# A change to a kernel

A Trainium2 kernel in Tile. Each change is traced through the code before it is run; then its result is given, and at the end why.

## The inputs

From the reference program:

~~~python
D_MODEL = 2048
BATCH = 1
SEQ = 256
DEPTH = 2
N_A = DEPTH // 2
N_B = DEPTH - N_A
A_QK_DIM = 128
A_V_DIM = 2 * A_QK_DIM
A_HEADS = D_MODEL // A_V_DIM
A_WIDTH = A_HEADS * A_V_DIM
B_HEAD_DIM = 128
B_HEADS = D_MODEL // B_HEAD_DIM
B_WIDTH = B_HEADS * B_HEAD_DIM
BLOCK = 128
NEG = -1e30
EPS = 1e-5
DN_ALPHA = (2.0 * DEPTH) ** 0.25
DN_BETA = (8.0 * DEPTH) ** -0.25
DEPTH_2 = 1
GRID_W = 64
CTX_LEN = 256
N_MIXERS = 2
S5_GROUP = 16
S5_GROUPS = D_MODEL // S5_GROUP
S5_STATE = 64
S5_DT_MIN = 0.001
S5_DT_MAX = 0.1
HG_HEADS = 16
HG_DK = D_MODEL // HG_HEADS
HG_DV = D_MODEL // HG_HEADS
HG_CHUNK = 32
MLP_HIDDEN = 4 * D_MODEL
NORM_EPS = 1e-6
_drawn_inputs = setup_inputs
def setup_inputs(seed=0):
    out = dict(first_inputs(seed))
    for name, value in second_inputs(seed + 1).items():
        if name != "x":
            out[name + "_2"] = value
    return out
def setup_inputs(seed=0):
    import zlib
    import numpy as np
    out = dict(_drawn_inputs(seed))
    spreads = {}
    factors = {'b_mod': 5.731,
     'a_lam_q1': 7.892,
     'a_lam_k1': 8.0,
     'a_lam_q2': 8.0,
     'a_lam_k2': 6.597,
     'a_subln_g': 25.873,
     'kv_b_mod': 8.0,
     'ctx_2': 83.456,
     'c_ctx_2': 158.848,
     'norm_mix_pre_2': 3.799,
     'norm_mix_post_2': 4.011,
     'norm_mlp_pre_2': 3.584,
     'norm_mlp_post_2': 4.133,
     's5_a_re_2': 200.0,
     's5_a_im_2': 3.732,
     's5_log_dt_2': 4.764,
     's5_b_re_2': 4.348,
     's5_b_im_2': 4.294,
     's5_c_re_2': 4.315,
     's5_c_im_2': 4.269}
    for name, (base, spread) in spreads.items():
        noise = np.random.default_rng([zlib.crc32(name.encode()), seed]).standard_normal(out[name].shape)
        drawn = base * np.exp(spread * noise) if base else spread * noise
        out[name] = __import__('jax').numpy.asarray(drawn.astype(out[name].dtype))
    for name, factor in factors.items():
        out[name] = (out[name] * factor).astype(out[name].dtype)
    return out
~~~

## The kernel

This version passes the check below. Parts that the changes do not touch are left out, as marked.

~~~python
import itertools
import math
import numpy as np
import concourse.bass as bass
import concourse.tile as tile
from concourse import mybir
from concourse.masks import make_identity
F32 = mybir.dt.float32
F32R = mybir.dt.float32r
I32 = mybir.dt.int32
AF = mybir.ActivationFunctionType
ALU = mybir.AluOpType
AX = mybir.AxisListType
PSUM = bass.MemoryType.PSUM
DRAM = bass.MemoryType.DRAM
ADD, SUB, MUL, MAX, MIN = ALU.add, ALU.subtract, ALU.mult, ALU.max, ALU.min
T = 256
KT = 16
# ... lines 19 to 22 left out
RMS_EPS = 1e-6
# ... lines 24 to 31 left out
VEC = {}
for _i, _n in enumerate(
    ["c", "c2", "cc"] + [f"bm0_{s}" for s in range(3)] + [f"bm1_{s}" for s in range(3)]
    + [f"bkv_{s}" for s in range(2)] + [f"bm2_{s}" for s in range(6)]
# ... lines 36 to 43 stand in the diff
def bc(ap, n):
    return bass.AP(tensor=ap.tensor, offset=ap.offset, ap=[list(d) for d in ap.ap] + [[0, n]])
class K:
    def __init__(self, tc, I, O):
        self.tc, self.nc, self.I, self.O = tc, tc.nc, I, O
# ... lines 49 to 54 left out
    def _split(self):
# ... lines 56 to 59 left out
        for i in range(2):
            raw = self.raw.tile([128, 1024], F32, name=f"w{j}_{i}", tag="raw")
            nc.sync.dma_start(raw, self.items[j][:, i * 1024:i * 1024 + 1024])
            h = self.hl.tile([128, 8, 128], F32R, name=f"wh{j}_{i}", tag="H")
            l = self.hl.tile([128, 8, 128], F32R, name=f"wl{j}_{i}", tag="L")
# ... lines 65 to 67 left out
            H.append(h)
            L.append(l)
# ... lines 70 to 73 left out
    def weights(self):
        self.prefetch(1 + self.ahead)
        self.bg()
# ... lines 77 to 80 left out
    def mm_t(self, a):
        H, L = self.weights()
        ps = self.pj.tile([128, T], F32, name="pj", tag="pj")
        for kt in range(KT):
            h, l = H[kt // 8][:, kt % 8], L[kt // 8][:, kt % 8]
            aH, aL = a(kt)
            self.nc.tensor.matmul(ps, h, aH, start=kt == 0, stop=False)
            self.nc.tensor.matmul(ps, h, aL, start=False, stop=False)
            self.nc.tensor.matmul(ps, l, aH, start=False, stop=kt == KT - 1)
        return ps
    def mm_n(self, a, half):
        H, L = self.weights()
        if half == 0:
            self.vps = self.pj.tile([128, 2, T], F32, name="pjv", tag="pj")
        ps = self.vps
        for i in range(2):
            s = slice(i * 128, i * 128 + 128)
            for k in range(8):
                aH, aL = a(8 * half + k)
                h = H[k // 4].rearrange("p a c -> p (a c)")[:, (k % 4) * T:(k % 4 + 1) * T]
                l = L[k // 4].rearrange("p a c -> p (a c)")[:, (k % 4) * T:(k % 4 + 1) * T]
# ... lines 102 to 106 left out
    def gemv(self, w, width, seg, c, outs, biases):
        nc = self.nc
        nv = len(outs)
        eng = yield
        for half in range(2):
            c0 = seg * 2048 + half * 1024
            g = acc = None
            npe = 0
            for ch in range(8):
                raw = []
                for i in range(2):
                    raw.append(self.rg.tile([128, 1024], F32, name="graw", tag="graw"))
# ... lines 119 to 164 left out
    def policy(self, *engines):
        self.pol = itertools.cycle(engines)
    def bg(self, n=1, eng=None):
        for _ in range(n):
            e = eng or next(self.pol)
            if e and self.bgq:
                try:
                    self.bgq[0][1].send(e)
                except StopIteration:
                    self.bgq.pop(0)
# ... lines 175 to 183 left out
        for _ in range(3):
# ... lines 185 to 196 left out
    def spread1(self, col, name="rb"):
        return self.spread(col[:, None, :], name)[:, 0]
    def colsum(self, ps, src, first, last, cols=None):
        cols = self.ones if cols is None else cols
        n = cols.shape[-1]
        for i in range(2):
            self.nc.tensor.matmul(ps[:, i, 0:n], src[:, i * 128:i * 128 + 128], cols,
                                  start=first and i == 0, stop=last and i == 1)
    def rstd(self, ps, scale, eps):
        v = self.sm.tile([128, 2], F32, name="var", tag="sm")
        self.nc.vector.tensor_scalar(v, ps, scale, eps, op0=MUL, op1=ADD)
        return self.rsqrt(v)
    def tmp(self, name="t"):
        return self.t1.tile([128, T], F32, name=name, tag="t1")
# ... lines 211 to 222 left out
    def affine_split(self, src, S, B, dst, pre=None):
        nc = self.nc
        for j in range(KT):
            u = self.tmp("u")
            nc.scalar.activation(u, src(j), AF.Identity, scale=S[:, j:j + 1], bias=B[:, j:j + 1])
            aH, aL = dst(j)
            nc.scalar.copy(aH, u)
            nc.vector.tensor_sub(aL, u, aH)
    def pair(self, name):
# ... lines 232 to 263 left out
    def s5_compact(self):
# ... lines 265 to 282 left out
        nc.scalar.activation(s2, r, AF.Sin, scale=0.5)
# ... lines 284 to 291 left out
        ta, tb, t2, t3 = sc4
# ... lines 293 to 326 left out
        pw = self.act.tile([128, 6, 128, 4], F32, name="pw", tag="act")
        cur, nxt = l4, (s[7], s[8])
        for lev in range(6):
# ... lines 330 to 344 left out
    def s5_inputs_table(self, W):
# ... lines 346 to 353 left out
        def load(hb):
            q = hb % 2
            nc.sync.dma_start(bs[q], self.I["s5b"][:, 8 * hb:8 * hb + 8])
            nc.sync.dma_start(ls[q], self.d_l[:, hb, 0:64].rearrange("p (i n s) -> p i n s", i=2, s=4))
# ... lines 358 to 381 left out
    def s5_outputs_table(self, W):
# ... lines 383 to 386 left out
        cs, ls = [], []
# ... lines 388 to 393 left out
        def load(hb):
            q = hb % 2
            nc.sync.dma_start(cs[q], self.I["s5c"][:, 8 * hb:8 * hb + 8])
            nc.sync.dma_start(ls[q], self.d_l[:, hb, 64:128].rearrange("p (i n s) -> p i n s", i=2, s=4))
# ... lines 398 to 402 left out
        for hb in range(16):
# ... lines 404 to 418 left out
            for i in range(4):
                for ri in range(2):
                    for g in range(2):
                        for d in range(2):
                            rows = slice(64 * d, 64 * d + 64)
# ... lines 424 to 442 left out
    def to_chunks(self, us, Ub, U, uc):
        nc = self.nc
        for s in range(2):
            o1 = self.m.tile([64, 8, 4, 16], F32, name="o1", tag="m")
            for tau in range(4):
                nc.tensor.transpose(o1[:, :, 3 - tau], us[s].rearrange("p (c t) -> p t c", t=4)[:, tau], self.idn)
            for q in range(2):
                nc.scalar.copy(uc[q][:, :, s], o1[:, 4 * q:4 * q + 4].rearrange("p g t h -> p g (t h)"))
        o2 = self.m.tile([128, 8, 64], F32, name="o2", tag="m")
        for g in range(8):
            nc.tensor.transpose(o2[:, g], uc[g // 4][:, g % 4].rearrange("p s x -> p (s x)"), self.idn[:64, :64])
        for s in range(2):
            rows = slice(64 * s, 64 * s + 64)
            nc.scalar.copy(Ub[rows, :, s], o2[rows])
        if U is not None:
            nc.scalar.copy(U, o2)
    def chunk_inputs(self, w, Ub, q, evac):
        nc = self.nc
        inc = [self.pj.tile([128, 8, 64], F32, name="inc", tag="pj") for _ in range(2)]
        for i in range(4):
            for ri in range(2):
                nc.tensor.matmul(inc[ri][:, 2 * i:2 * i + 2], w[:, i, ri], Ub[:, 4 * q + i], start=True, stop=True)
        for ri in range(2):
            evac(ri, inc[ri])
    def run(self):
        tc, I = self.tc, self.I
        from contextlib import ExitStack
        with ExitStack() as es:
            pool = lambda name, bufs, **kw: es.enter_context(tc.tile_pool(name=name, bufs=bufs, **kw))
# ... lines 472 to 477 left out
            self.d_pw = dp.tile([128, 6, 512], F32, name="d_pw")
            self.cp = pool("consts", 1)
            self.vt = pool("vecs", 1)
            self.sm = pool("small", 6)
            self.raw = pool("raw", 4)
            self.rg = pool("rg", 4)
            self.t1 = pool("t1", 6)
            self.ga = pool("ga", 1)
            self.sq = pool("sq", 2)
            self.pj = pool("pj", 3, space=PSUM)
# ... lines 488 to 492 left out
            self.x = xr.tile([128, KT, T], F32, name="xres")
            mod = lambda n: self.vt.tile([128, KT], F32, name=n)
            self.m0 = [mod(f"m0_{i}") for i in range(3)]
            self.m1 = [mod(f"m1_{i}") for i in range(3)]
# ... lines 497 to 499 left out
            w0, w1, wk, w2 = I["w_mod0"], I["w_mod1"], I["w_kvmod"], I["w_mod2"]
            for i in (1, 0, 2):
                self.bg_add(f"m0_{i}", self.gemv(w0, 6144, i, "c", [self.m0[i]], [f"bm0_{i}"]))
            for i in (1, 0):
                self.bg_add(f"mk_{i}", self.gemv(wk, 4096, i, "c", [self.mk[i]], [f"bkv_{i}"]))
            for i in (1, 0):
                self.bg_add(f"m1_{i}", self.gemv(w1, 6144, i, "c", [self.m1[i]], [f"bm1_{i}"]))
# ... lines 507 to 509 left out
            self.bg_add("m1_2", self.gemv(w1, 6144, 2, "c", [self.m1[2]], ["bm1_2"]))
            for i in (2, 4, 3, 5):
                self.bg_add(f"m2_{i}", self.gemv(w2, 12288, i, "c2", [self.m2[i]], [f"bm2_{i}"]))
            items = [I["a_v"][j - 32] if 32 <= j < 48 else I["a_in"][j] for j in self.a_order()]
            items += [I["a_out"][j] for j in range(16)]
            items += [I["kv_k"][j] for j in range(16)] + [I["kv_v"][j] for j in range(16)]
            items += [I["b_in"][h + 16 * i] for h in range(16) for i in range(2)]
            items += [I["b_out"][j] for j in range(16)]
            items += [I["glu"][j + 16 * i] for j in range(16) for i in range(2)]
            for q in range(4):
                items += [I["mlp_in"][q * 16 + j] for j in range(16)]
                items += [I["mlp_out"][q, j] for j in range(16)]
            self.stream_init(items)
            with tc.tile_pool(name="act0", bufs=3) as self.act:
                self.startup()
            with tc.tile_pool(name="act", bufs=5) as self.act:
# ... lines 526 to 532 stand in the diff
    def V(self, n):
        i = VEC[n] * KT
        return self.vecs[:, i:i + KT]
    def consts(self):
        nc, I = self.nc, self.I
        cp = self.cp
        self.vecs = cp.tile([128, NV * KT], F32, name="vecs")
        nc.sync.dma_start(self.vecs, I["vecs"])
        lam = cp.tile([128, 6], F32, name="lam")
        nc.sync.dma_start(lam, I["lam"])
        self.subg = cp.tile([128, 2], F32, name="subg")
        self.dcol = cp.tile([128, 64], F32, name="dcol")
        nc.sync.dma_start(self.dcol, I["s5d"])
        self.bf = cp.tile([16, 1], F32, name="bf")
        nc.sync.dma_start(self.bf, I["bf"])
        self.idn = cp.tile([128, 128], F32, name="idn")
        make_identity(nc, self.idn)
# ... lines 550 to 556 stand in the diff
        self.cz = {}
        th = cp.tile([128, 3 * KT], F32, name="cth")
        cs = cp.tile([128, 3 * KT], F32, name="csilu")
        nc.scalar.activation(th, self.vecs[:, 0:3 * KT], AF.Tanh, scale=0.5)
        nc.vector.scalar_tensor_tensor(cs, th, 1.0, self.vecs[:, 0:3 * KT], op0=ADD, op1=MUL)
        nc.vector.tensor_scalar(cs, cs, 0.5, None, op0=MUL)
        for i, n in enumerate(("c", "c2", "cc")):
            self.cv[n] = cs[:, i * KT:(i + 1) * KT]
        for n in ("c", "c2"):
            z = cp.tile([128, KT, 32], F32, name="cz" + n)
# ... lines 567 to 571 left out
        self.sel = cp.tile([128, 4, 2], F32, name="sel")
        nc.vector.tensor_copy(self.sel, self.idn.rearrange("p (q x) -> p q x", q=4)[:, :, 0:2])
        pr = cp.tile([128, 2], F32, name="lampr")
# ... lines 575 to 577 left out
        le = cp.tile([128, 2], F32, name="lame")
        nc.scalar.activation(le, lp, AF.Exp)
        self.nlam = cp.tile([128, 1], F32, name="nlam")
# ... lines 581 to 583 left out
        self.dm = cp.tile([128, 384], F32, name="dm")
        ji = self.sq.tile([128, 384], I32, name="ji", tag="sq")
# ... lines 586 to 594 left out
            for base in (16, 0, 32, 48):
                o += [base + 2 * h, base + 2 * h + 1]
        return o
    def startup(self):
# ... lines 599 to 605 stand in the diff
        self.bg_finish("m0_0")
    def layer0(self):
        nc, V = self.nc, self.V
        m0 = self.m0
        s1 = self.vt.tile([128, KT], F32, name="s1_0")
        nc.vector.tensor_scalar(s1, m0[1], 1.0, None, op0=ADD)
        self.prefetch(2)
        h_ = self.pair("h")
        self.affine_split(lambda j: self.x[:, j], s1, m0[0], h_)
        o1 = self.act.tile([128, 2, 8, T], F32R, name="o1", tag="act")
# ... lines 616 to 618 left out
        o_ = lambda kt: (oo[kt // 8][:, 0, kt % 8], oo[kt // 8][:, 1, kt % 8])
# ... lines 620 to 623 left out
        st = {}
        def scores(h, i):
# ... lines 626 to 634 left out
            mx = self.sm.tile([128, 2], F32, name="mx", tag="sm")
            nc.vector.tensor_reduce(mx, pp, axis=AX.X, op=MAX, negate=True)
            s = self.sm.tile([128, 2], F32, name="se", tag="sm")
            for c in range(2):
                nc.scalar.activation(pp[:, c], pp[:, c], AF.Exp, bias=mx[:, c:c + 1], accum_out=s[:, c:c + 1])
            r = self.sm.tile([128, 2], F32, name="sr", tag="sm")
# ... lines 641 to 645 left out
        def trans():
            ps = self.m.tile([128, 384], F32, name="tp", tag="m")
            nc.tensor.transpose(ps[:, 0:128], a[:, 0:128], self.idn)
            nc.tensor.transpose(ps[:, 128:256], a[:, 128:256], self.idn)
            nc.tensor.transpose(ps[:, 256:384], a[:, 256:384], self.idn)
            nc.scalar.copy(aT, ps)
        def pv():
            ps = self.m.tile([128, 2, T], F32, name="pv", tag="m")
            for e in range(2):
                es = slice(e * 128, e * 128 + 128)
# ... lines 656 to 659 left out
            for e in range(2):
                nc.scalar.activation(p[:, e], ps[:, e], AF.Square)
        def stats():
            ps = self.m.tile([128, 2, 1], F32, name="ss", tag="m")
            for e in range(2):
                self.colsum(ps, p[:, e], e == 0, e == 1)
            st["r"] = self.rstd(ps[:, :, 0], 1.0 / 256, LN_EPS)
# ... lines 667 to 669 left out
        def gate(h):
            rb = self.spread1(st["r"])
            for e in range(2):
                j = 2 * h + e
                f = self.tmp("of")
                nc.vector.tensor_mul(f, o[:, e], rb)
                aH, aL = o_(j)
# ... lines 677 to 683 stand in the diff
                self.flush(gen)
            if h >= 4 and oo[1] is None:
                oo[1] = self.act.tile([128, 2, 8, T], F32R, name="o2", tag="act")
                self.policy(*POL0)
# ... lines 688 to 708 left out
            for i in range(2):
                ps = self.mm_t(h_)
                t = self.tmp("tg")
                nc.scalar.activation(t, ps, AF.Tanh, scale=0.5)
                nc.vector.scalar_tensor_tensor(sg[:, i], t, 1.0, ps, op0=ADD, op1=MUL)
            prev = h
        trans()
        pv()
        stats()
        gate_s()
# ... lines 719 to 736 stand in the diff
        g, b = self.V(f"lg{ln}"), self.V(f"lb{ln}")
        if rms:
            mw = self.vt.tile([128, KT, 3], F32, name="mw")
# ... lines 740 to 747 left out
            v.tensor_reduce(ms, mq, axis=AX.X, op=ADD)
# ... lines 749 to 751 left out
        n = 3 if rms else 1
        p0 = self.m.tile([128, 2, 1], F32, name="p0", tag="m")
        kb = self.vt.tile([128, T], F32, name=f"kb{ln}")
        st = None
        for j in range(KT):
            ps = self.mm_t(o_)
            yg = self.tmp("yg")
            nc.scalar.mul(yg, ps, gate[:, j:j + 1])
            v.scalar_tensor_tensor(z[:, j], z[:, j], ALPHA, yg, op0=MUL, op1=ADD)
            if j < 8:
                self.colsum(p0, z[:, j], j == 0, j == 7)
            if j == 7:
                nm = self.sm.tile([128, 2], F32, name="nm", tag="sm")
                v.tensor_scalar(nm, p0[:, :, 0], -1.0 / 1024, None, op0=MUL)
                nc.scalar.copy(kb, self.spread1(nm))
                st = self.m.tile([128, 2, 2, 3], F32, name="st", tag="m")
            for i in ([j - 8, j] if j >= 8 else []):
                v.tensor_add(z[:, i], z[:, i], kb)
                sq = self.tmp("zsq")
                nc.scalar.activation(sq, z[:, i], AF.Square)
                first, last = i == 0, i == KT - 1
                self.colsum(st[:, 0], z[:, i], first, False, mw[:, i] if rms else None)
                self.colsum(st[:, 1], sq, False, last, mw[:, i, 0:2] if rms else None)
        tl = lambda name: self.sm.tile([128, 2], F32, name=name, tag="sm")
        mr = self.vt.tile([128, 2, 2], F32, name=f"mr{ln}")
        nm = mr[:, 0]
        v.tensor_scalar(nm, st[:, 0, :, 0], -1.0 / 2048, None, op0=MUL)
        q, var = tl("lq"), tl("lv")
        v.tensor_mul(q, nm, nm)
        v.scalar_tensor_tensor(var, st[:, 1, :, 0], 1.0 / 2048, q, op0=MUL, op1=SUB)
# ... lines 782 to 784 left out
        sp = self.spread(mr, "lnb")
        if rms:
            a, c = tl("ra"), tl("rc")
            v.scalar_tensor_tensor(a, st[:, 0, :, 1], 2.0, nm, op0=MUL, op1=MUL)
            v.scalar_tensor_tensor(c, q, ms[:, 0:1], a, op0=MUL, op1=ADD)
            v.tensor_add(c, c, st[:, 1, :, 1])
            v.scalar_tensor_tensor(a, nm, ms[:, 1:2], st[:, 0, :, 2], op0=MUL, op1=ADD)
            v.tensor_mul(c, c, r)
            v.scalar_tensor_tensor(c, a, 2.0, c, op0=MUL, op1=ADD)
            v.tensor_mul(c, c, r)
# ... lines 795 to 804 stand in the diff
        for i in (1, 0):
# ... lines 806 to 812 stand in the diff
        wzL = self.t1.tile([128, KT, 16], F32R, name="wzL", tag="t1")
        nc.scalar.copy(wzH, wz)
        nc.vector.tensor_sub(wzL, wz, wzH)
        zf = self.m.tile([16, T], F32, name="zf", tag="m")
        for kt in range(KT):
            aH, aL = k_(kt)
            nc.tensor.matmul(zf, wzH[:, kt], aH, start=kt == 0, stop=False)
            nc.tensor.matmul(zf, wzH[:, kt], aL, start=False, stop=False)
            nc.tensor.matmul(zf, wzL[:, kt], aH, start=False, stop=kt == KT - 1)
        for j in range(KT):
            nc.scalar.activation(z[:, j], z[:, j], AF.Identity, scale=V("lg0")[:, j:j + 1], bias=V("lb0")[:, j:j + 1])
        fz = self.t1.tile([16, T], F32, name="fz", tag="t1")
        fa = self.t1.tile([16, T], F32, name="fa", tag="t1")
        F = self.cp.tile([16, T], F32, name="F")
        nc.vector.tensor_scalar(fz, zf, self.bf[:, 0:1], None, op0=ADD)
        nc.scalar.activation(fa, fz, AF.Abs)
        nc.scalar.activation(fa, fa, AF.Tanh, scale=0.5)
# ... lines 830 to 833 left out
        nc.vector.tensor_tensor_scan(F, self.ones[:16].to_broadcast([16, T]), fa, 0.0, op0=MUL, op1=ADD)
        nid = self.cp.tile([16, 16], F32, name="nid")
        nc.vector.tensor_scalar(nid, self.idn[:16, :16], -1.0, None, op0=MUL)
        fp = self.m.tile([128, 2, 16], F32, name="fp", tag="m")
        for i in range(2):
            nc.tensor.transpose(fp[:, i], F[:, i * 128:i * 128 + 128], self.idn[:16, :16])
# ... lines 840 to 846 stand in the diff
            if j < 16:
                ps = self.mm_t(k_)
                t = self.kv.tile([128, T], F32, name=f"k{j}", tag="kv")
                nc.scalar.copy(t, ps)
                kT.append(t)
            else:
                ps = self.mm_n(k_, j % 2)
                if j % 2:
                    for h in range(2):
                        t = self.kv.tile([128, 2, 128], F32, name=f"v{j - 17 + h}", tag="kv")
                        nc.scalar.copy(t, ps[:, :, h * 128:h * 128 + 128])
                        v.append(t)
# ... lines 859 to 862 left out
        nc.vector.tensor_scalar(s1, self.m1[1], 1.0, None, op0=ADD)
        h_ = self.pair("h1")
        self.affine_split(lambda j: z[:, j], s1, self.m1[0], h_)
# ... lines 866 to 872 left out
        def scores(h):
# ... lines 874 to 879 left out
            mx = self.sm.tile([128, 2], F32, name="mx1", tag="sm")
            s = self.sm.tile([128, 2], F32, name="se1", tag="sm")
            for i in range(2):
                r = slice(128 * i, 256 * i + 128)
                nc.vector.scalar_tensor_tensor(a[:, r], ps[:, r], FT[:, i, h:h + 1], mask[:, r], op0=ADD, op1=ADD)
                nc.vector.tensor_reduce(mx[:, i:i + 1], a[:, r], axis=AX.X, op=MAX, negate=True)
                nc.scalar.activation(a[:, r], a[:, r], AF.Exp, bias=mx[:, i:i + 1], accum_out=s[:, i:i + 1])
            r2 = self.sm.tile([128, 2], F32, name="sr1", tag="sm")
            nc.vector.reciprocal(r2, s)
            for i in range(2):
                r = slice(128 * i, 256 * i + 128)
                nc.vector.tensor_scalar(a[:, r], a[:, r], r2[:, i:i + 1], None, op0=MUL)
        def trans():
            ps = self.m.tile([128, 384], F32, name="tp1", tag="m")
            for i in range(3):
                nc.tensor.transpose(ps[:, 128 * i:128 * i + 128], a[:, 128 * i:128 * i + 128], self.idn)
            nc.scalar.copy(aT, ps)
        def pv(h):
            ps = self.m.tile([128, T], F32, name="pv1", tag="m")
# ... lines 899 to 901 left out
            f = self.tmp("of1")
            nc.vector.scalar_tensor_tensor(f, ps, 0.5, sg, op0=MUL, op1=MUL)
            aH = self.kv.tile([128, T], F32R, name=f"oH{h}", tag="kv")
            aL = self.kv.tile([128, T], F32R, name=f"oL{h}", tag="kv")
            nc.scalar.copy(aH, f)
            nc.vector.tensor_sub(aL, f, aH)
            o.append((aH, aL))
        def start_ctx():
            if self.ctx is None and all(n not in ("mc_0", "mc_1") for n, _ in self.bgq):
                Sc, Bc = self.small_bg("sc", V("mixpre"), self.mc[1], None, self.mc[0])
# ... lines 912 to 918 stand in the diff
            nc.scalar.mul(qT, ps, QS)
            if h:
                trans()
# ... lines 922 to 924 left out
            t = self.tmp("tg1")
            nc.scalar.activation(t, ps, AF.Tanh, scale=0.5)
            nc.vector.scalar_tensor_tensor(sg, t, 1.0, ps, op0=ADD, op1=MUL)
            scores(h)
        trans()
        pv(15)
# ... lines 931 to 1003 stand in the diff
                    us.append(u)
                uc = [self.sq.tile([64, 4, 2, 64], F32, name="uc", tag="sq") for _ in range(2)]
                self.to_chunks(us, ub[b % 2], U[:, b], uc)
# ... lines 1007 to 1013 stand in the diff
                        if k == 0:
                            v.tensor_copy(dst[64:128], ps[64:128, :, 63:0:-1])
# ... lines 1016 to 1037 stand in the diff
                    nc.sync.dma_start(vt[q].rearrange("p n t r h -> p n (t r h)"), self.d_v[b, :, 8 * q:8 * q + 8])
                mt = self.rg.tile([128, 2, 2, 4, 4, 16], F32, name="ml", tag="graw")
                for s in range(2):
                    rows = slice(64 * s, 64 * s + 64)
                    nc.gpsimd.memset(mt[rows, 1 - s], 0.0)
                    nc.sync.dma_start(mt[rows, s].rearrange("p q t i h -> p q (t i h)"),
                                      self.d_m[2 * b:2 * b + 2, rows].rearrange("q p x -> p q x"))
# ... lines 1045 to 1051 stand in the diff
                        for e in range(2):
                            for s in range(2):
                                nc.tensor.matmul(y[64 * s:64 * s + 64, :, 4 * q + i], sn[:, 2 * i + s, e],
                                                 vt[q][:, 2 * i + s, :, e], start=q + i + e == 0, stop=False)
# ... lines 1056 to 1059 left out
                y2 = self.sq.tile([128, 4, 8, 16], F32, name="y2", tag="sq")
                z = zb[:, b % 2].rearrange("p (t i h) -> p t i h", t=4, i=8)
                nc.scalar.activation(y2, y, AF.Square)
                v.tensor_scalar(y2, y2, 0.044715, 1.0, op0=MUL, op1=ADD)
# ... lines 1064 to 1071 stand in the diff
                    for t in range(4):
                        nc.tensor.transpose(zt[:, :, t], z[rows, t].rearrange("p g h -> p (g h)"),
                                            self.idn[rows, rows])
                    ztf = zt.rearrange("p c t -> p (c t)")
                    aH, aL = z_(2 * b + s)
# ... lines 1077 to 1083 stand in the diff
        nc.vector.memset(gw, 1.0)
        v.tensor_mul(gw[:, :, 1], gs, gs)
        y = U.rearrange("p b i c -> p (b i c)").rearrange("p (j t) -> p j t", j=KT)
        ss = self.m.tile([128, 2, 4], F32, name="ys", tag="m")
        def sums(j):
            xq, xy, sq = pend.pop(0)
            self.colsum(ss, xq, j == 0, False)
            self.colsum(ss[:, :, 1:], xy, False, False, gs[:, j:j + 1])
            self.colsum(ss[:, :, 2:], sq, False, j == KT - 1, gw[:, j])
        pend = []
        for j in range(KT):
            pa = self.mm_t(z_)
            af = self.tmp("ga")
# ... lines 1097 to 1099 left out
            xq = self.tmp("xq")
            nc.scalar.activation(xq, x[:, j], AF.Square)
            pg = self.mm_t(z_)
            t = self.tmp("gg")
            nc.scalar.activation(t, pg, AF.Tanh, scale=0.5)
            v.scalar_tensor_tensor(y[:, j], t, 1.0, af, op0=ADD, op1=MUL)
            sq = self.tmp("ysq")
            nc.scalar.activation(sq, y[:, j], AF.Square)
            xy = self.tmp("xy")
            v.tensor_mul(xy, x[:, j], y[:, j])
            pend.append((xq, xy, sq))
# ... lines 1111 to 1115 left out
        r = self.rstd(ss[:, :, 2], 0.25 / 2048, RMS_EPS)
        v.tensor_copy(rr[:, 0], r)
        a = self.sm.tile([128, 2], F32, name="ga2", tag="sm")
# ... lines 1119 to 1122 left out
        v.tensor_copy(rr[:, 1], self.rstd(a, 1.0 / 2048, RMS_EPS))
        sp = self.spread(rr, "rrb")
        self.rb = sp[:, 1]
        for j in range(KT):
            v.scalar_tensor_tensor(y[:, j], y[:, j], gs[:, j:j + 1], sp[:, 0], op0=MUL, op1=MUL)
            v.tensor_add(x[:, j], x[:, j], y[:, j])
    def mlp(self):
        nc, V = self.nc, self.V
        v = nc.vector
        x = self.x
        S2, B2 = self.small_bg("p2", V("mlppre"), self.m2[4], None, self.m2[3])
        h_ = self.pair("h2")
        def xn(j):
            t = self.tmp("xn")
            v.tensor_mul(t, x[:, j], self.rb)
            return t
        self.affine_split(xn, S2, B2, h_)
# ... lines 1140 to 1146 stand in the diff
                ps = self.mm_t(h_)
                r = self.tmp("r")
                nc.scalar.activation(r, ps, AF.Relu)
                f = self.tmp("r2")
# ... lines 1151 to 1154 left out
            for j in range(KT):
# ... lines 1156 to 1160 left out
                if q == 3:
                    if pend is not None:
                        self.colsum(ss3, pend, j == 1, False)
                    sq = self.tmp("msq")
                    nc.scalar.activation(sq, acc[:, j], AF.Square)
                    pend = sq
        self.colsum(ss3, pend, False, True)
        self.bg_finish("m2_5")
        rb = self.spread1(self.rstd(ss3[:, :, 0], 1.0 / 2048, RMS_EPS))
        gs2 = self.vt.tile([128, KT], F32, name="gs2")
        v.tensor_mul(gs2, self.m2[5], V("mlppost"))
        for j in range(KT):
            v.scalar_tensor_tensor(acc[:, j], acc[:, j], gs2[:, j:j + 1], rb, op0=MUL, op1=MUL)
# ... lines 1174 to 1176 left out
def _cols(w):
    k, n = w.shape
    return np.ascontiguousarray(w.reshape(k // 128, 128, n // 128, 128).transpose(2, 1, 0, 3)).reshape(
        n // 128, 128, k)
def _cols2(w):
    k, n = w.shape
    return np.ascontiguousarray(w.reshape(2, 8, 128, n // 256, 256).transpose(3, 0, 2, 1, 4)).reshape(
        n // 128, 128, k)
def _col(v):
    return np.ascontiguousarray(v.reshape(KT, 128).T)
def _tr(x):
    return np.ascontiguousarray(x.reshape(T, KT, 128).transpose(2, 1, 0))
def _layout(i):
# ... lines 1190 to 1205 left out
        vecs[ix] = _col(v[n])
    o["vecs"] = np.concatenate(vecs, axis=1)
    g = a["a_subln_g"][0]
    o["lam"] = np.stack([a["a_lam_q1"][0], a["a_lam_k1"][0], a["a_lam_q2"][0], a["a_lam_k2"][0],
# ... lines 1210 to 1216 stand in the diff
    o["a_in"] = _cols(a["a_w_in"][0])
    o["a_v"] = _cols2(a["a_w_in"][0][:, 4096:6144])
    o["a_out"] = _cols(a["a_w_out"][0])
    o["kv_k"] = _cols(a["kv_w"][:, :2048])
    o["kv_v"] = _cols2(a["kv_w"][:, 2048:4096])
    o["wz"] = a["kv_w"][:, 4096:].reshape(KT, 128, 16).transpose(1, 0, 2)
# ... lines 1223 to 1227 left out
    def gp(z):
        z = z.reshape(2, 8, 2, 8, *z.shape[2:])
        return z.transpose(0, 4, 1, 3, 2, *range(5, z.ndim)).reshape(128, 128, *z.shape[5:])
    ldt = np.broadcast_to(a["s5_log_dt_2"][0][:, :, None], (2, 128, 64))
    o["s5a"] = np.stack([gp(a["s5_a_re_2"][0]), gp(a["s5_a_im_2"][0]), gp(ldt)], axis=1)
    o["s5b"] = np.stack([gp(a["s5_b_re_2"][0]), gp(a["s5_b_im_2"][0])], axis=2)
    o["s5c"] = np.stack([gp(a[f"s5_c_{n}_2"][0].transpose(0, 1, 3, 2)) for n in ("re", "im")], axis=2)
    d = np.zeros((2, 64, 64), a["s5_d_2"].dtype)
    d[:, :16] = a["s5_d_2"][0].reshape(8, 2, 8, 16).transpose(1, 3, 0, 2).reshape(2, 16, 64)
    o["s5d"] = d.reshape(128, 64)
    return {n: np.ascontiguousarray(z) for n, z in o.items()}
def kernel(**inputs):
# ... lines 1240 to 1245 left out
    out = nc.dram_tensor("out_y", (128, KT, T), F32, kind="ExternalOutput").ap()
# ... lines 1247 to 1250 left out
    return np.ascontiguousarray(y.transpose(2, 1, 0)).reshape(1, T, KT * 128)
~~~

## The check

Each version is built for the chip and then run in the instruction-level simulator with its race detector on. The run must end, and the outputs must be finite and agree with the reference within bounds. A version can fail by a data race, a semaphore race, a deadlock, NaN or inf, wrong values, a read of memory that it has not written, or a refusal by the build. The simulator fills memory that was never written with NaN and refuses most reads of bytes that still belong to an earlier tile. Tile gives a tile its slot at its first write; tiles of one tag take their slots in the order in which the code first writes them, while other ready work may be reordered; a deadlock over slots is found when the kernel is built. The race detector takes semaphore waits and drains, with what follows from them, as order. Queue order serves between TensorE's matmuls and transposes, except in the row-tile case below; on another engine it does not order a compute instruction's write after an earlier compute instruction's read, whatever the distance. It also counts as data races, when nothing orders them, two engines on one PSUM bank and 32-partition quadrant, reads included; two matmuls from different row tiles of one tiling mode into one bank and quadrant; and two Pool instructions in which different Q7 cores both read or both write the same 16 partitions, the cores being counted from each operand's start partition. A wait on an engine's compute instruction covers its earlier compute instructions. Most reads of SBUF or PSUM bytes last written under another tensor's name are refused, padding included.

## Change 1, to the kernel above

~~~diff
--- before.py
+++ after.py
@@ -36,8 +36,19 @@
     + ["lg0", "lg1", "lb0", "lb1", "mixpre", "mixpost", "mlppre", "mlppost"]):
     VEC[_n] = _i
 NV = len(VEC)
-NSEG = 4
-POL0 = ("dve", "pe", "dve", None)
+SEGS = ((2, 3), (2, 1))
+P_START = ("pe",)
+P_L0A = ('dve',)
+P_KV = ("pe",)
+P_QG = ("pe",)
+P_W = ("pe",)
+P_GLU = ("pe", None)
+P_MLP = ("dve", None, None)
+P_ON0 = ('dve', 'dve', 'dve', None)
+P_ON1 = ("pe",)
+BG_V = 3
+BG_W = 0
+POL0 = ('dve', 'dve', 'dve', None)
 def view(t, off, dims):
     return bass.AP(tensor=t.tensor, offset=t.offset + off,
                    ap=[list(t.ap[0])] + [list(d) for d in dims])
@@ -526,7 +537,7 @@
                 self.layer0()
             with tc.tile_pool(name="kv", bufs=32) as self.kv, tc.tile_pool(name="act1", bufs=3) as self.act:
                 self.layer1()
-            with tc.tile_pool(name="s5s", bufs=NSEG) as self.sp, tc.tile_pool(name="s5u", bufs=1) as self.up:
+            with tc.tile_pool(name="s5s", bufs=1) as self.sp, tc.tile_pool(name="s5u", bufs=1) as self.up:
                 self.s5_mix()
             with tc.tile_pool(name="act3", bufs=5) as self.act:
                 self.mlp()
@@ -550,7 +561,7 @@
         self.ones = cp.tile([128, 1], F32, name="ones")
         nc.vector.memset(self.ones, 1.0)
         self.s0 = cp.tile([128, 128, 2], F32, name="s0")
-        self.rbc = cp.tile([128, T], F32, name="rbc")
+        self.rx = cp.tile([128, 64], F32, name="rx")
         self.ub = cp.tile([128, 8, 2, 64], F32, name="ub")
         nc.gpsimd.memset(self.ub, 0.0)
         self.cv = {}
@@ -599,7 +610,7 @@
         nc, I = self.nc, self.I
         self.s5_load()
         self.consts()
-        self.policy("pe")
+        self.policy(*P_START)
         self.bg(16)
         nc.sync.dma_start(self.x, I["x"])
         self.s5_compact()
@@ -677,7 +688,7 @@
                 nc.scalar.copy(aH, f)
                 nc.vector.tensor_sub(aL, f, aH)
         self.side.append(gen)
-        self.policy("pe")
+        self.policy(*P_L0A)
         prev = None
         for h in range(8):
             if h == 4:
@@ -719,18 +730,30 @@
         gate(prev)
         self.bg_finish("m0_2")
         self.ctx_rms()
-        self.out_norm(o_, m0[2], 0)
+        self.policy(*P_ON0)
+        self.norm = self.out_norm(o_, m0[2], 0)
     def ctx_rms(self):
-        nc = self.nc
-        ps = self.m.tile([128, 2, 1], F32, name="cs", tag="m")
-        for q in range(4):
-            c = self.rg.tile([128, 4, T], F32, name="craw", tag="graw")
-            nc.sync.dma_start(c, self.I["ctx"][:, 4 * q:4 * q + 4])
-            for j in range(4):
-                sq = self.tmp("csq")
-                nc.scalar.activation(sq, c[:, j], AF.Square)
-                self.colsum(ps, sq, q + j == 0, q * 4 + j == KT - 1)
-        nc.scalar.copy(self.rbc, self.spread1(self.rstd(ps[:, :, 0], 1.0 / 2048, RMS_EPS)))
+        nc, v = self.nc, self.nc.vector
+        q = self.sm.tile([128, 4], F32, name="cq", tag="sm")
+        for i in range(4):
+            c = self.rg.tile([128, 1024], F32, name="craw", tag="graw")
+            nc.sync.dma_start(c, self.I["ctxn"][:, 1024 * i:1024 * i + 1024])
+            nc.scalar.activation(c, c, AF.Square, accum_out=q[:, i:i + 1])
+        w = self.sm.tile([128, 2], F32, name="cw", tag="sm")
+        v.tensor_add(w, q[:, 0::2], q[:, 1::2])
+        r = self.rstd(w, 1.0 / 2048, RMS_EPS)
+        sel = self.t1.tile([128, 256], F32, name="csel", tag="t1")
+        tk = self.sm.tile([128, 4], F32, name="ctk", tag="sm")
+        v.tensor_reduce(tk, view(self.idn, 3, [[-1, 4], [4, 32]]), axis=AX.X, op=ADD)
+        ck = self.t1.tile([128, 32], F32, name="cck", tag="t1")
+        v.tensor_reduce(ck, self.idn.rearrange("p (c t) -> p c t", t=4), axis=AX.X, op=ADD)
+        ps = self.m.tile([128, 2, 32], F32, name="rx", tag="m")
+        for i in range(2):
+            l = sel[:, 128 * i:128 * i + 128]
+            v.tensor_scalar(l.rearrange("p (s t h) -> p s t h", s=2, t=4), view(tk, 0, [[0, 2], [1, 4], [0, 16]]),
+                            r[:, i:i + 1], None, op0=MUL)
+            nc.tensor.matmul(ps[:, i], l, ck, start=True, stop=True)
+        nc.scalar.copy(self.rx, ps.rearrange("p i c -> p (i c)"))
     def out_norm(self, o_, gate, ln, rms=False):
         nc, v = self.nc, self.nc.vector
         z = self.x
@@ -795,10 +818,11 @@
             v.tensor_scalar(c, c, ms[:, 2:3], 1.0 / 2048, op0=ADD, op1=MUL)
             v.tensor_scalar(c, c, RMS_EPS, None, op0=ADD)
             rb = self.spread1(self.rsqrt(c))
-        for j in range(KT):
+        def norm(j):
             v.tensor_add(z[:, j], z[:, j], sp[:, 0])
             v.tensor_mul(z[:, j], z[:, j], sp[:, 1])
-        return rb if rms else None
+            return z[:, j]
+        return (norm, rb) if rms else norm
     def layer1(self):
         nc, V = self.nc, self.V
         z = self.x
@@ -806,7 +830,7 @@
             self.bg_finish(f"mk_{i}")
         S, B = self.small_bg("lk", V("lg0"), self.mk[1], V("lb0"), self.mk[0])
         k_ = self.pair("k")
-        self.affine_split(lambda j: z[:, j], S, B, k_)
+        self.affine_split(self.norm, S, B, k_)
         wz = self.t1.tile([128, KT, 16], F32, name="wz", tag="t1")
         nc.gpsimd.dma_start(wz, self.I["wz"])
         wzH = self.t1.tile([128, KT, 16], F32R, name="wzH", tag="t1")
@@ -840,7 +864,7 @@
         FT = self.cp.tile([128, 2, 16], F32, name="FT")
         nc.vector.tensor_copy(FT, fp)
         kT, v = [], []
-        self.policy("pe")
+        self.policy(*P_KV)
         vgen = self.s5_outputs_table(self.act.tile([128, 4096], F32, name="gen2_ws", tag="act"))
         self.side.append(vgen)
         for j in range(32):
@@ -912,7 +936,7 @@
                 self.ctx = self.ctx_states(Sc, Bc)
                 self.side.append(self.ctx)
         self.ctx = None
-        self.policy("pe")
+        self.policy(*P_QG)
         for h in range(16):
             start_ctx()
             ps = self.mm_t(h_)
@@ -931,73 +955,100 @@
         for n in ("mc_1", "mc_0", "m1_2"):
             self.bg_finish(n)
         start_ctx()
-        self.rb = self.out_norm(lambda kt: o[kt], self.m1[2], 1, rms=True)
+        self.policy(*P_ON1)
+        self.norm, self.rb = self.out_norm(lambda kt: o[kt], self.m1[2], 1, rms=True)
         self.flush(self.ctx)
-        for j in range(KT):
-            nc.scalar.activation(z[:, j], z[:, j], AF.Identity, scale=V("lg1")[:, j:j + 1], bias=V("lb1")[:, j:j + 1])
     def ctx_states(self, S, B):
         nc, v = self.nc, self.nc.vector
         sx = self.act.tile([128, 4096], F32, name="ctx_ws", tag="act")
-        pws = [sx[:, 512 + 192 * q:704 + 192 * q].rearrange("p (l n k) -> p l n k", l=6, k=4) for q in range(2)]
-        incs = [sx[:, 896 + 1024 * q:1920 + 1024 * q].rearrange("p (n r c) -> p n r c", r=2, c=64) for q in range(2)]
-        t1, t2 = sx[:, 2944:3456], sx[:, 3456:3968]
+        pws = [sx[:, 384 * q:384 * q + 384].rearrange("p (l n k) -> p l n k", l=6, k=4) for q in range(2)]
+        inc = sx[:, 768:2816].rearrange("p (n r c) -> p n r c", r=2, c=64)
+        t1, t2 = sx[:, 2816:3328], sx[:, 3328:3840]
+        sb = sx[:, 3840:3872].rearrange("p (k j) -> p k j", k=2)
+        sf = sx[:, 3872:4000].rearrange("p (i k b) -> p i k b", i=8, k=2)
+        nc.scalar.copy(sb[:, 0], S)
+        nc.scalar.copy(sb[:, 1], B)
+        e = self.sq.tile([128, 8, 64], F32, name="esel", tag="sq")
+        nc.scalar.copy(e.rearrange("p i (t h) -> p i t h", t=4), view(self.idn, 0, [[16, 8], [0, 4], [1, 16]]))
+        ps = self.m.tile([128, 8, 2, 8], F32, name="sf", tag="m")
+        for i in range(8):
+            for s in range(2):
+                nc.tensor.matmul(ps[64 * s:64 * s + 64, i], e[:, i], sb[:, :, s::2], start=True, stop=True)
+        nc.scalar.copy(sf, ps)
+        def load(b):
+            u = self.sq.tile([128, 8, 64], F32, name="uctx", tag="sq")
+            nc.sync.dma_start(u, self.I["ctxu"][:, b])
+            nc.sync.dma_start(pws[b % 2].rearrange("p l n k -> p l (n k)"), self.d_pw[:, :, 64 * b:64 * b + 64])
+            return u
+        un = load(0)
+        yield
         for b in range(8):
-            us = []
-            for s in range(2):
-                j = 2 * b + s
-                u = self.tmp("uc_u")
-                nc.sync.dma_start(u, self.I["ctx"][:, j])
-                v.scalar_tensor_tensor(u, u, S[:, j:j + 1], self.rbc, op0=MUL, op1=MUL)
-                nc.scalar.activation(u, u, AF.Identity, bias=B[:, j:j + 1])
-                us.append(u)
-            uc = [self.sq.tile([64, 4, 2, 64], F32, name="uc", tag="sq") for _ in range(2)]
-            self.to_chunks(us, self.ub, None, uc)
+            u, pw = un, pws[b % 2]
+            if b < 7:
+                un = load(b + 1)
+            v.tensor_mul(u, u, view(self.rx, 0, [[0, 8], [1, 64]]))
+            for i in range(8):
+                nc.scalar.activation(u[:, i], u[:, i], AF.Identity, scale=sf[:, i, 0, b:b + 1], bias=sf[:, i, 1, b:b + 1])
             for q in range(2):
                 w = self.rg.tile([128, 4, 2, 128], F32, name="wc", tag="graw")
                 nc.sync.dma_start(w.rearrange("p i r x -> p (i r x)"), self.d_w[2 * b + q])
-                inc, pw = incs[q], pws[q]
-                nc.sync.dma_start(pw.rearrange("p l n k -> p l (n k)"),
-                                  self.d_pw[:, :, 64 * b + 32 * q:64 * b + 32 * q + 32])
-                def evac(ri, ps):
-                    nc.scalar.copy(inc[0:64, :, ri], ps[0:64])
-                    nc.scalar.copy(inc[64:128, :, ri], ps[64:128, :, ::-1])
-                self.chunk_inputs(w, self.ub, q, evac)
                 yield
-                n = 64
-                flat = inc.rearrange("p n r c -> p (n r) c")
-                for lev in range(6):
-                    n //= 2
-                    A = view(pw, lev * 32, [[4, 8], [0, 2], [0, n]])
-                    Bm = view(pw, lev * 32 + 2, [[4, 8], [-1, 2], [0, n]])
-                    x1 = t1[:, 0:16 * n].rearrange("p (g r c) -> p g r c", r=2, c=n)
-                    x2 = t2[:, 0:16 * n].rearrange("p (g r c) -> p g r c", r=2, c=n)
-                    v.tensor_mul(x1, inc[:, :, :, 0:2 * n:2], A)
-                    v.tensor_mul(x2, view(inc, 64, [[128, 8], [-64, 2], [2, n]]), Bm)
-                    v.tensor_add(x1, x1, inc[:, :, :, 1:2 * n:2])
-                    v.tensor_add(inc[:, :, :, 0:n], x1, x2)
-                g = 16 * b + 8 * q
-                v.tensor_copy(self.s0[:, g:g + 8], inc[:, :, :, 0])
-                yield
+                ps = [self.pj.tile([128, 4, 2, 64], F32, name="inc", tag="pj") for _ in range(2)]
+                for i in range(4):
+                    for ri in range(2):
+                        for s in range(2):
+                            rows = slice(64 * s, 64 * s + 64)
+                            nc.tensor.matmul(ps[ri][:, i, s], w[rows, i, ri], u[rows, 4 * q + i], start=True, stop=True)
+                for ri in range(2):
+                    p = ps[ri].rearrange("p i s c -> p (i s) c")
+                    nc.scalar.copy(inc[0:64, 8 * q:8 * q + 8, ri], p[0:64])
+                    nc.scalar.copy(inc[64:128, 8 * q:8 * q + 8, ri], p[64:128, :, ::-1])
+            yield
+            n = 64
+            for lev in range(6):
+                n //= 2
+                for q in range(2 if lev == 0 else 1):
+                    g = 8 if lev == 0 else 16
+                    A = view(pw, 64 * lev + 32 * q, [[4, g], [0, 2], [0, n]])
+                    Bm = view(pw, 64 * lev + 32 * q + 2, [[4, g], [-1, 2], [0, n]])
+                    x1 = t1[:, 0:2 * g * n].rearrange("p (g r c) -> p g r c", r=2, c=n)
+                    x2 = t2[:, 0:2 * g * n].rearrange("p (g r c) -> p g r c", r=2, c=n)
+                    y = inc[:, 8 * q:8 * q + g]
+                    v.tensor_mul(x1, y[:, :, :, 0:2 * n:2], A)
+                    v.tensor_mul(x2, view(y, 64, [[128, g], [-64, 2], [2, n]]), Bm)
+                    v.tensor_add(x1, x1, y[:, :, :, 1:2 * n:2])
+                    v.tensor_add(y[:, :, :, 0:n], x1, x2)
+                if lev == 0:
+                    yield
+            v.tensor_copy(self.s0[:, 16 * b:16 * b + 16], inc[:, :, :, 0])
+            yield
     def s5_mix(self):
         nc, V = self.nc, self.V
         v = nc.vector
         x, rb = self.x, self.rb
-        nb = 8 // NSEG
-        G = 16 * nb
-        S = [self.sp.tile([128, G, 2, 64], F32, name=f"S{i}", tag="S") for i in range(NSEG)]
+        segs = []
+        for n in (n for pair in SEGS for n in pair):
+            b = segs[-1].stop if segs else 0
+            segs.append(range(b, b + n))
+        seg = {b: k for k, r in enumerate(segs) for b in r}
+        S = [self.sp.tile([128, 16 * len(r), 2, 64], F32, name=f"S{k}", tag=f"S{k}") for k, r in enumerate(segs)]
         U = self.up.tile([128, 8, 8, 64], F32, name="U")
         S1, B1 = self.small_bg("p1", V("mixpre"), self.m2[1], None, self.m2[0])
-        self.policy("pe")
+        self.policy(*P_W)
         st = self.ga.tile([128, 1280], F32, name="scan_t", tag="ws1")
         AB = st[:, 0:512].rearrange("p (n q r) -> p n q r", q=2, r=2)
         nc.sync.dma_start(st[:, 0:512], self.d_pw[:, 0])
         ub = [self.ub, self.ga.tile([128, 8, 2, 64], F32, name="ub2", tag="gacc")]
         nc.gpsimd.memset(ub[1], 0.0)
-        for k in range(NSEG):
-            for b in range(nb * k, nb * k + nb):
+        for k, r in enumerate(segs):
+            for b in r:
+                self.bg(BG_W)
                 us = []
                 for s in range(2):
                     j = 2 * b + s
+                    self.norm(j)
+                    nc.scalar.activation(x[:, j], x[:, j], AF.Identity, scale=V("lg1")[:, j:j + 1],
+                                         bias=V("lb1")[:, j:j + 1])
                     u = self.tmp("u5")
                     v.scalar_tensor_tensor(u, x[:, j], S1[:, j:j + 1], rb, op0=MUL, op1=MUL)
                     nc.scalar.activation(u, u, AF.Identity, bias=B1[:, j:j + 1])
@@ -1007,7 +1058,7 @@
                 for q in range(2):
                     w = self.rg.tile([128, 4, 2, 128], F32, name="wl", tag="graw")
                     nc.sync.dma_start(w.rearrange("p i r x -> p (i r x)"), self.d_w[2 * b + q])
-                    n0 = 16 * (b - nb * k) + 8 * q
+                    n0 = 16 * (b - r.start) + 8 * q
                     def evac(ri, ps):
                         dst = S[k][:, n0:n0 + 8, ri, 1:64]
                         nc.scalar.copy(dst[0:64], ps[0:64, :, 0:63])
@@ -1016,22 +1067,29 @@
                         else:
                             nc.scalar.copy(dst[64:128], ps[64:128, :, 63:0:-1])
                     self.chunk_inputs(w, ub[b % 2], q, evac)
-            nc.scalar.copy(S[k][:, :, :, 0], self.s0[:, G * k:G * k + G])
-        def scan(k):
-            o = 512 + 6 * G * k
-            t = st[:, o:o + 4 * G].rearrange("p (n q r) -> p n q r", q=2, r=2)
-            u = st[:, o + 4 * G:o + 6 * G].rearrange("p (n r) -> p n r", r=2)
+            nc.scalar.copy(S[k][:, :, :, 0], self.s0[:, 16 * r.start:16 * r.stop])
+        def scan(pair):
             for c in range(63):
-                v.tensor_mul(t, view(S[k], c, [[128, G], [64, 2], [0, 2]]), AB[:, G * k:G * k + G])
-                v.tensor_add(u, t[:, :, 0], S[k][:, :, :, c + 1])
-                v.tensor_add(S[k][:, :, :, c + 1], u, t[:, :, 1])
-        zR = [None] * NSEG
+                for k in pair:
+                    G, g = 16 * len(segs[k]), 16 * segs[k].start
+                    o = 512 + 6 * g
+                    t = st[:, o:o + 4 * G].rearrange("p (n q r) -> p n q r", q=2, r=2)
+                    u = st[:, o + 4 * G:o + 6 * G].rearrange("p (n r) -> p n r", r=2)
+                    v.tensor_mul(t, view(S[k], c, [[128, G], [64, 2], [0, 2]]), AB[:, g:g + G])
+                    v.tensor_add(u, t[:, :, 0], S[k][:, :, :, c + 1])
+                    v.tensor_add(S[k][:, :, :, c + 1], u, t[:, :, 1])
+        zR = {}
         zb = self.ga.tile([128, 2, 512], F32, name="zb", tag="gacc")
-        z_ = lambda kt: (zR[kt // (2 * nb)][:, kt % (2 * nb), 0], zR[kt // (2 * nb)][:, kt % (2 * nb), 1])
-        for k in range(NSEG):
-            scan(k)
-            for b in range(nb * k, nb * k + nb):
-                self.bg(3)
+        def z_(kt):
+            k = seg[kt // 2]
+            i = kt - 2 * segs[k].start
+            return zR[k][:, i, 0], zR[k][:, i, 1]
+        starts = [sum(len(p) for p in SEGS[:i]) for i in range(len(SEGS))]
+        for k, r in enumerate(segs):
+            if k in starts:
+                scan(range(k, k + len(SEGS[starts.index(k)])))
+            for b in r:
+                self.bg(BG_V)
                 vt = []
                 for q in range(2):
                     vt.append(self.rg.tile([128, 8, 4, 2, 16], F32, name="vl", tag="graw"))
@@ -1045,7 +1103,7 @@
                 y = self.m.tile([128, 4, 8, 16], F32, name="y5", tag="m")
                 for q in range(2):
                     sn = self.raw.tile([128, 8, 2, 64], F32, name="sn", tag="raw")
-                    n = 16 * (b - nb * k) + 8 * q
+                    n = 16 * (b - r.start) + 8 * q
                     nc.scalar.copy(sn[0:64], S[k][0:64, n:n + 8])
                     nc.scalar.copy(sn[64:128], S[k][64:128, n:n + 8, :, ::-1])
                     for i in range(4):
@@ -1064,8 +1122,8 @@
                 v.tensor_mul(y2, y2, y)
                 nc.scalar.activation(y2, y2, AF.Tanh, scale=GELU_C)
                 v.scalar_tensor_tensor(z, y2, 1.0, y, op0=ADD, op1=MUL)
-                if b == nb * k:
-                    zR[k] = self.sp.tile([128, 2 * nb, 2, T], F32R, name=f"z{k}", tag="S")
+                if b == r.start:
+                    zR[k] = self.sp.tile([128, 2 * len(r), 2, T], F32R, name=f"z{k}", tag=f"S{k}")
                 for s in range(2):
                     rows = slice(64 * s, 64 * s + 64)
                     zt = self.pj.tile([128, 64, 4], F32, name="zt", tag="pj")
@@ -1077,7 +1135,7 @@
                     nc.scalar.mul(aH, ztf, 0.5)
                     v.scalar_tensor_tensor(aL, ztf, 0.5, aH, op0=MUL, op1=SUB)
         self.bg_finish("m2_2")
-        self.policy("pe", None)
+        self.policy(*P_GLU)
         gs = self.vt.tile([128, KT], F32, name="gs1")
         v.scalar_tensor_tensor(gs, self.m2[2], 0.5, V("mixpost"), op0=MUL, op1=MUL)
         gw = self.vt.tile([128, KT, 2], F32, name="gw")
@@ -1140,7 +1198,7 @@
         d_ = self.pair("d")
         acc = self.act_tile(F32, "acc")
         ss3 = self.m.tile([128, 2, 1], F32, name="ys3", tag="m")
-        self.policy("dve", None, None)
+        self.policy(*P_MLP)
         pend = None
         for q in range(4):
             for j in range(KT):
@@ -1210,7 +1268,8 @@
                          g[:128], g[128:]], axis=1)
     o["bf"] = a["kv_b_f"].reshape(16, 1)
     o["x"] = _tr(a["x"][0])
-    o["ctx"] = _tr(a["ctx_2"][0])
+    o["ctxn"] = a["ctx_2"][0].reshape(2, 128, 2048).transpose(1, 0, 2).reshape(128, 4096)
+    o["ctxu"] = a["ctx_2"][0].reshape(64, 4, 8, 2, 8, 16)[:, ::-1].transpose(3, 1, 5, 2, 4, 0).reshape(128, 8, 8, 64)
     o["w_mod0"], o["w_mod1"] = a["w_mod"][0], a["w_mod"][1]
     o["w_kvmod"] = a["kv_w_mod"]
     o["w_mod2"] = a["w_mod_2"][0]
~~~

### Trace

1. Hunks in order.
- Constants: `NSEG` becomes `SEGS = ((2, 3), (2, 1))`; policies get names; `P_L0A` and `POL0` move `gemv` steps to "dve".
- `s5s` pool: `bufs` 4 to 1.
- `rbc` [128,256] becomes `rx` [128,64].
- Policy calls take the named tuples; `P_ON0`, `P_ON1` are new calls.
- `ctx_rms` rewritten: `craw` (graw), `cq`, `cw`, `ctk` (sm), `csel`, `cck` (t1), PSUM `rx` (m).
- `out_norm` returns a closure `norm(j)` reading `sp`; `layer1` passes it to `affine_split`.
- The `lg1` affine moves into `s5_mix`.
- `ctx_states` rewritten: new carving of `sx`, `esel` and `uctx` (sq), PSUM `sf` (m), PSUM `inc` (pj) with half-height operands.
- `s5_mix`: tags `S0..S3`, paired scans, new `z_`, `n0`, `n`, `zR[k]` under `S{k}`.
- Layout: `ctxn`, `ctxu` replace `ctx`.

2. `ctx_rms`. `ctxn[p]` holds token p, then token 128+p, 2048 values each. So `q[:,0::2] + q[:,1::2]` gives q0+q1 and q2+q3, the two full sums. `view(self.idn, 3, [[-1, 4], [4, 32]])` reads column 3−t+4c, range 0..127, so `tk[p,t]` is 1 where p%4 = 3−t. `ck[p,c]` is 1 where p//4 = c. The matmul gives `rx[(s t h), 32i+c]` = rstd of token 128i+4c+3−t. `ctxu` is (chunk, reversed t, b, s, i, h) transposed to (s, t, h, b, i, chunk), the same token. Both matmuls use all 128 rows and are single `start=True` groups on disjoint columns. Both halves of `sel` are written before use. This agrees.

3. `sx` carving: `pws` 0..768 (6·16·4 = 384 each, matching the 64-wide `d_pw` slice per level), `inc` 768..2816 (16·2·64), `t1`, `t2` 512 each to 3840, `sb` 32, `sf` 128, ending at 4000 of 4096. Nothing overlaps.

4. `sf`. `e[p,i,(t h)] = idn[p,16i+h]`; `sb[:, :, s::2]` picks j = 2b+s. The output `ps[64*s:64*s+64, i]` is [64,2,8], so `sf[(s t h), i, k, b]` is the scale or bias of channel 16i+h of column tile 2b+s. Both operands start at partition 0, so there is one row tile; the two s values write different quadrants. All 128×128 elements are written before `nc.scalar.copy(sf, ps)`.

5. The new `inc` matmuls. `ps[ri]` is [128,4,2,64] fp32 = 2048 bytes per partition, exactly one bank. The line is `nc.tensor.matmul(ps[ri][:, i, s], w[rows, i, ri], u[rows, 4 * q + i], start=True, stop=True)` with `rows = slice(64 * s, 64 * s + 64)`.
- b=0, q=0, i=0, ri=0, s=0: operands on partitions 0–63, K=64, M=128; output `ps[0]`, partitions 0–127, bytes 0..255.
- Next instruction, s=1: operands on partitions 64–127; output `ps[0]`, partitions 0–127, bytes 256..511.
- Last trip, b=7, q=1, i=3, ri=1: the same pairing at bytes 1536..2047 of `ps[1]`.

The Trainium skill, "TensorE: Matmul & The Clock Gate", says the row position of a tile follows the start partition of `lhsT` and `rhs`. These are therefore row tiles 0 and 64 of one 64×128 mode, writing one bank in all four quadrants. Does anything separate them? Both read the same `w` (one DMA) and `u[:, 4q+i]` (one activation over all 128 partitions). The s=1 matmul consumes nothing that follows from the s=0 matmul, so no wait on TensorE lies between. Only queue order remains, which the check does not accept across row tiles. The Trainium skill, "PSUM — Partial Sum Buffer", states that different row tiles may not access one bank at once, whatever the columns, and that software must synchronise them. The removed `chunk_inputs` call used `w[:, i, ri]` over 128 rows with the zero-padded `ub`, a single tile. The `zt` transposes, which also slice `rows`, take a fresh `pj` tile per s. The new line does neither: a PSUM bank race on the first `ctx_states` block, on every schedule.

6. Values of that block, apart from the race. `ps[ri]` flattened as (i s) matches the old `inc[ri][:, 2i:2i+2]`. Level 0 runs q=0,1 with g=8, n=32: 2·8·32 = 512 fits `t1`. Level 1 has g=16, n=16: 512. Level 5 has n=1. The `pw` offset 64·lev+32q matches 16 groups × 4 per level. `s0[:, 16b:16b+16]` covers all 128 groups by b=7.

7. `sq` slots (2). `esel` and u(0) fill them; u(1) takes the slot of `esel`, freed after the `sf` matmuls; u(b+1) needs u(b−1), whose readers come earlier in the code. Two `uctx` tiles stay live across yields. Whether `spread` or the layer-1 setup also draws on `sq` is in lines left out.

8. Deferred `norm`. In `layer1`, `affine_split` calls `src(j)` once per j, so each `z[:, j]` is normalised once, before the `lg0` activation. In `s5_mix`, j = 2b+s runs 0..15 once each, `norm` then `lg1` affine then `u5`, the old order per column. `sp` now lives as long as `rb`; the pool that `spread` uses is left out, so the slot pressure cannot be counted.

9. Segments: b ranges 0–1, 2–4, 5–6, 7; `starts` = [0, 2]; scans cover (0,1) and (2,3). `S[k]` takes 8192 bytes per b, 64 KiB in total, equal to the old 4×16 KiB; `zR[k]` at 4096 per b fits its tag. Scan scratch: offsets 512, 704, 992, 1184 with lengths 192, 288, 192, 96, ending at 1280, the size of `st`. `z_(9)`: segment 1, i = 9−4 = 5 of 6.

10. Can `zR[1]` deadlock on its single slot? Its first write, at b=2, needs `S[1]` released, which needs the `sn` copies of b=4. `raw` has 4 slots: b=2 and b=3 take four `sn` tiles; b=4 reuses those of b=2, freed by the `y5` matmuls of b=2, which do not read `zR[1]`. The `sn` copies need no `pj` or `graw` slot. The printed lines form no cycle.

11. Policy changes only choose the engine inside `gemv`, whose body is left out; `bg_finish`, or the `bgq` test in `start_ctx`, makes sure that each vector is complete before its printed use. `self.bg(0)` does nothing. `self.ub` keeps its memset for `s5_mix`.

12. Weighing. No printed line exceeds space, breaks an operand rule or closes a slot cycle; steps 7, 8 and 11 leave a build-time deadlock possible only through unseen lines. Indices and layouts agree. The fault of step 5 is certain once the run reaches `ctx_states` in layer 1: back-to-back matmuls from row tiles 0 and 64 into the bank of `ps[0]`. The version is expected to build and then fail with a data race on PSUM.

Verdict before the run: it fails with a data race (chance of passing: 7 in 100).

### Result

The version failed with a data race.

~~~text
PsumBankConflict: PSUM bank conflict (core 0): PE WRITE(inc_12600) and the earlier PE WRITE(inc_12600) both use PSUM bank 1, partitions 0-31, and nothing orders them: the earlier instruction is PE instruction #7784 and engine PE is only synchronized with PE instructions through #7716. PSUM collision: two Tensor Engine matmuls from different row tiles (stationary operands at SBUF partitions 0 and 64, tiling mode 64x128) write the same PSUM bank quadrant (partitions 0-127 and 0-127) without ordering. The PE array runs different row tiles of one tiling mode concurrently; on trn2 this is NRT error 1004 (PSUM_COLLISION) at 4 or more fp32 columns per matmul and silently wrong sums at 1-2 columns.
Prior Instruction I-12602 :  PE Matmult wait:S[DMAHW3_49]>=1296 out=[dt.float32@inc_12600_set:[[512, 128], [1, 64]]] in=[dt.float32@uctx_12401_set:[[512, 64], [1, 64]], dt.float32@wc_12495_set:[[1024, 64], [1, 128]]] start_tensor_calc=True stop_tensor_calc=True tile_size=(64, 128) tile_position=(0, 0) 
Current Instruction I-12603 :  PE Matmult out=[dt.float32@inc_12600_set+64:[[512, 128], [1, 64]]] in=[dt.float32@uctx_12401_set+32768:[[512, 64], [1, 64]], dt.float32@wc_12495_set+65536:[[1024, 64], [1, 128]]] start_tensor_calc=True stop_tensor_calc=True tile_size=(64, 128) tile_position=(64, 0) 
~~~

## Trying a fix

Step 5 found this fault. I-12602 and I-12603, at tile positions (0, 0) and (64, 0), write columns 0 and +64 of inc_12600 in bank 1; PE is synchronized only through #7716, before #7784. The repair must keep each `s` in its own bank; indexing `ps` by `s` needs no extra tile.

~~~diff
--- before.py
+++ after.py
@@ -999,9 +999,8 @@
                         for s in range(2):
                             rows = slice(64 * s, 64 * s + 64)
-                            nc.tensor.matmul(ps[ri][:, i, s], w[rows, i, ri], u[rows, 4 * q + i], start=True, stop=True)
-                for ri in range(2):
-                    p = ps[ri].rearrange("p i s c -> p (i s) c")
-                    nc.scalar.copy(inc[0:64, 8 * q:8 * q + 8, ri], p[0:64])
-                    nc.scalar.copy(inc[64:128, 8 * q:8 * q + 8, ri], p[64:128, :, ::-1])
+                            nc.tensor.matmul(ps[s][:, i, ri], w[rows, i, ri], u[rows, 4 * q + i], start=True, stop=True)
+                for s in range(2):
+                    nc.scalar.copy(inc[0:64, 8 * q + s:8 * q + 8:2], ps[s][0:64])
+                    nc.scalar.copy(inc[64:128, 8 * q + s:8 * q + 8:2], ps[s][64:128, :, :, ::-1])
             yield
             n = 64
~~~

Each `inc` PSUM tile fills one 2 KiB bank and now receives one row tile only; reuse of a `pj` slot waits for its copies. The strided slice names four groups, 2i+s, with both `ri` planes, so `inc` keeps its layout. Tile and copy counts stay two and four per q, so slot pressure is unchanged. The copies gain a dimension, as the `sn` copies already have. A later race or wrong value that this stop hid remains the main risk. Chance of passing: 87 in 100.

The patched version passed the check.

The run confirms that the build and the whole check accept the patched version, with the race gone and the strided copies placing groups 2i+s rightly in `inc`; it was not run on a chip. The patch cures the fault: each row tile has its own bank, with no added order. The "must" of the try is too strict: a wait that orders the two row tiles, or the former 128-row operands with the zero padding, would also remove this race. The half-height operands stay, as do the two `pj` tiles per q, so nothing is given up. No other printed place needs mending: the `zt` transposes take a tile per s.

## Why change 1 failed

The deciding rule comes from the Trainium skill, "PSUM — Partial Sum Buffer": different row tiles of one tiling mode may not write one bank quadrant together, even on disjoint columns. Before the change, `chunk_inputs` protected these lines by contracting all 128 partitions against the zero-padded `ub`, which is a single tile. A chip would be harmed too: at 64 columns per matmul, the skill and the message both give error 1004.

The trace in hindsight. Step 5 decided it and holds. Steps 7, 8 and 11 rested on left-out lines (`spread`, its pool, the `gemv` body). The version built and ran, which settles their doubts about a slot deadlock. The patched version passed with only the `inc` matmul and its copies changed, which supports the layouts of steps 2 to 4 and 9 in the simulator, and those of step 6 except its `(i s)` flattening of `ps[ri]`, which the patch replaced. No run tested those hunks alone. The trace named no second fault, and none showed.

To carry over. When a change replaces a 128-row matmul with operands sliced into row tiles, such as at partitions 0 and 64, check that different row tiles of one tiling mode write different banks or quadrants, or that a wait or an explicit drain orders them. A PSUM tile for each row tile, as here, is the simple way. Disjoint columns of one bank and TensorE queue order do not separate them.
